# A change to a kernel

A Trainium2 kernel in raw Bass for eight cores. Each change is traced through the code before it is run; then its result is given, and at the end why.

## The reference

~~~python
import jax, jax.numpy as jnp
from jax import lax
import numpy as np
D_MODEL = 1024
BATCH = 8
SEQ = 2048
DEPTH = 1
DEC_BATCH = 128
DEC_SEQ = 8
PAST_LEN = 16384
PAGE_SIZE = 128
D_A = D_MODEL
D_B = D_MODEL
K_A = 3
K_B = 31
PLE_DIM = 256
EPS = 1e-6
LN_EPS = 1e-5
SPLITS = [D_A, 2 * D_A, 3 * D_A, 4 * D_A,
          4 * D_A + D_B, 4 * D_A + 2 * D_B, 4 * D_A + 3 * D_B,
          4 * D_A + 3 * D_B + D_MODEL]
D_IN = 4 * D_A + 3 * D_B + 2 * D_MODEL
kernel_name = "hybrid_shortconv_conformer_conv_decoder_step"
def _rmsnorm(x, g):
    xf = x.astype(jnp.float32)
    y = xf * lax.rsqrt(jnp.mean(xf * xf, axis=-1, keepdims=True) + EPS)
    return (y * g.astype(jnp.float32)).astype(x.dtype)
def _layernorm(x, g, b):
    xf = x.astype(jnp.float32)
    mu = jnp.mean(xf, axis=-1, keepdims=True)
    xc = xf - mu
    var = jnp.mean(xc * xc, axis=-1, keepdims=True)
    y = xc * lax.rsqrt(var + LN_EPS) * g.astype(jnp.float32) + b.astype(jnp.float32)
    return y.astype(x.dtype)
def _causal_dwconv(x_ext, w):
    c = x_ext.shape[-1]
    return lax.conv_general_dilated(
        x_ext, w[:, None, :].astype(x_ext.dtype), window_strides=(1,), padding='VALID',
        dimension_numbers=('NWC', 'WIO', 'NWC'), feature_group_count=c)
def _layer(h, p, buf_a, buf_b, g_mix, w_in, w_conv_a, w_out_a, w_conv_b, b_conv_b,
           ln_g, ln_b, w_out_b, w_o, w_pe, g_ple, w_pg):
    u = _rmsnorm(h, g_mix)
    proj = jnp.einsum('ntd,de->nte', u, w_in)
    a_b, a_c, a_h, a_z, b_v, b_g, b_z, gate_a, gate_b = jnp.split(proj, SPLITS, axis=-1)
    s = a_c * a_h
    ext_a = jnp.concatenate([buf_a.astype(s.dtype), s], axis=1)
    ya = a_b * _causal_dwconv(ext_a, w_conv_a) * jax.nn.silu(a_z)
    ya = jnp.einsum('ntc,cd->ntd', ya, w_out_a)
    new_buf_a = ext_a[:, -(K_A - 1):]
    v = b_v * jax.nn.sigmoid(b_g)
    ext_b = jnp.concatenate([buf_b.astype(v.dtype), v], axis=1)
    c = _causal_dwconv(ext_b, w_conv_b) + b_conv_b
    yb = jax.nn.silu(_layernorm(c, ln_g, ln_b)) * jax.nn.silu(b_z)
    yb = jnp.einsum('ntc,cd->ntd', yb, w_out_b)
    new_buf_b = ext_b[:, -(K_B - 1):]
    m = jax.nn.sigmoid(gate_a) * ya + jax.nn.sigmoid(gate_b) * yb
    h = h + jnp.einsum('ntd,de->nte', m, w_o)
    pe = jnp.einsum('ntp,pd->ntd', p.astype(h.dtype), w_pe)
    pg = jax.nn.sigmoid(jnp.einsum('ntd,de->nte', _rmsnorm(h, g_ple), w_pg))
    h = h + pg * pe
    return h, new_buf_a, new_buf_b
def setup_inputs(seed: int = 0) -> dict:
    key = jax.random.key(seed)
    ks = jax.random.split(key, 24)
    f32 = jnp.float32
    def nrm(k, shape, scale):
        return jax.random.normal(k, shape, f32) * scale
    return {
        "x_prompt": nrm(ks[0], (BATCH, SEQ, D_MODEL), 1.0),
        "x_sample": nrm(ks[1], (DEC_BATCH, DEC_SEQ, D_MODEL), 1.0),
        "state_conv_a": nrm(ks[2], (DEPTH, DEC_BATCH, K_A - 1, D_A), 1.0),
        "state_conv_b": nrm(ks[3], (DEPTH, DEC_BATCH, K_B - 1, D_B), 0.5),
        "p_prompt": nrm(ks[4], (DEPTH, BATCH, SEQ, PLE_DIM), 1.0),
        "p_sample": nrm(ks[5], (DEPTH, DEC_BATCH, DEC_SEQ, PLE_DIM), 1.0),
        "g_mix": 1.0 + nrm(ks[6], (DEPTH, D_MODEL), 0.02),
        "w_in": nrm(ks[7], (DEPTH, D_MODEL, D_IN), D_MODEL ** -0.5),
        "w_conv_a": nrm(ks[8], (DEPTH, K_A, D_A), K_A ** -0.5),
        "w_out_a": nrm(ks[9], (DEPTH, D_A, D_MODEL), D_A ** -0.5),
        "w_conv_b": nrm(ks[10], (DEPTH, K_B, D_B), K_B ** -0.5),
        "b_conv_b": nrm(ks[11], (DEPTH, D_B), 0.02),
        "ln_g": 1.0 + nrm(ks[12], (DEPTH, D_B), 0.02),
        "ln_b": nrm(ks[13], (DEPTH, D_B), 0.02),
        "w_out_b": nrm(ks[14], (DEPTH, D_B, D_MODEL), D_B ** -0.5),
        "w_o": nrm(ks[15], (DEPTH, D_MODEL, D_MODEL), D_MODEL ** -0.5),
        "w_pe": nrm(ks[16], (DEPTH, PLE_DIM, D_MODEL), PLE_DIM ** -0.5),
        "g_ple": 1.0 + nrm(ks[17], (DEPTH, D_MODEL), 0.02),
        "w_pg": nrm(ks[18], (DEPTH, D_MODEL, D_MODEL), D_MODEL ** -0.5),
        "g_final": 1.0 + nrm(ks[19], (D_MODEL,), 0.02),
    }
def reference(x_prompt, x_sample, state_conv_a, state_conv_b, p_prompt, p_sample,
              g_mix, w_in, w_conv_a, w_out_a, w_conv_b, b_conv_b, ln_g, ln_b,
              w_out_b, w_o, w_pe, g_ple, w_pg, g_final):
    n_p = x_prompt.shape[0]
    hp, hs = x_prompt, x_sample
    na_p, nb_p, na_s, nb_s = [], [], [], []
    for i in range(DEPTH):
        lw = (g_mix[i], w_in[i], w_conv_a[i], w_out_a[i], w_conv_b[i], b_conv_b[i],
              ln_g[i], ln_b[i], w_out_b[i], w_o[i], w_pe[i], g_ple[i], w_pg[i])
        za = jnp.zeros((n_p, K_A - 1, D_A), hp.dtype)
        zb = jnp.zeros((n_p, K_B - 1, D_B), hp.dtype)
        hp, ba, bb = _layer(hp, p_prompt[i], za, zb, *lw)
        na_p.append(ba)
        nb_p.append(bb)
        hs, sa, sb = _layer(hs, p_sample[i], state_conv_a[i], state_conv_b[i], *lw)
        na_s.append(sa)
        nb_s.append(sb)
    y_prompt = _rmsnorm(hp, g_final)
    y_sample = _rmsnorm(hs, g_final)
    return (y_prompt, y_sample, jnp.stack(na_p), jnp.stack(nb_p), jnp.stack(na_s), jnp.stack(nb_s))
~~~

## The kernel

This version passes the check below. Parts that the changes do not touch are left out, as marked.

~~~python
import contextlib
import numpy as np
import concourse.bass as bass
import concourse.mybir as mybir
from concourse.bass_utils import run_bass_kernel_spmd
F32 = mybir.dt.float32
BF16 = mybir.dt.bfloat16
AF = mybir.ActivationFunctionType
ALU = mybir.AluOpType
D = 1024
NCH = 8
KB = 31
EPS = 1e-6
LN_EPS = 1e-5
NTOK = 2176
V_GMIX, V_GPLE, V_BCONV, V_LNG, V_LNB = 0, 8, 16, 24, 32
V_WCA = 40
NV = 64
NPH = 8
NBL = 256
NQ = 8
NLAG = 5
NWIN = 336
CHUNKS = [(0, 512), (512, 512), (1024, 512), (1536, 512), (2048, 128)]
class Sched:
# ... lines 26 to 32 left out
    def alias(self, new, old):
        got = set()
        for r in old:
            w = self.last_writer.get(r)
            if w is not None:
                got.add(w)
            got.update(self.readers.get(r, {}).values())
            got |= self.inherit.get(r, set())
        for r in new:
            self.inherit[r] = self.inherit.get(r, set()) | got
    def add(self, eng, fn, reads=(), writes=(), dma=None):
# ... lines 44 to 52 left out
        for r in writes:
            deps |= self.inherit.pop(r, set())
# ... lines 55 to 75 left out
        self.ops.append(dict(eng=eng, chan=chan, fn=fn, deps=keep, dma=dma, seq=seq,
# ... lines 77 to 80 left out
    def emit(self, final_wait_eng="sp"):
# ... lines 82 to 89 left out
        for o in ops:
            if o["signal"] and o["chan"] not in chans:
                chans.append(o["chan"])
        with contextlib.ExitStack() as st:
# ... lines 94 to 126 left out
            def _(e):
                run("pe", e)
            @block.scalar
            def _(e):
                run("act", e)
            @block.vector
            def _(e):
                run("dve", e)
            @block.gpsimd
            def _(e):
                run("pool", e)
            @block.sync
            def _(e):
                run("sp", e)
def build_program():
    nc = bass.Bass("TRN2", target_bir_lowering=False)
    def din(name, shape):
        return nc.dram_tensor(name, shape, F32, kind="ExternalInput").ap()
    def dout(name, shape):
        return nc.dram_tensor(name, shape, F32, kind="ExternalOutput").ap()
    x_d = din("x", [NTOK, D])
    pT_d = din("pT", [128, 2, NTOK])
    sa_d = din("sa", [128, NCH, 32])
    h8_d = din("h8", [NCH, 128, NQ, 80])
    sbh_d = din("sbh", [352, D])
    w_in = din("w_in", [72, 128, D])
    w_oa = din("w_oa", [8, 128, D])
    w_ob = din("w_ob", [8, 128, D])
    w_o = din("w_o", [128, NCH, D])
    w_pg = din("w_pg", [128, NCH, D])
    w_pe = din("w_pe", [128, 2, D])
    tw_d = din("tw", [128, NCH * NQ * NLAG * NPH])
    mask_d = din("mask", [128, 128])
    vecs_d = din("vecs", [128, NV])
    gfin_d = din("gfin", [128, D])
    ident_d = din("ident", [128, 128])
    y_d = dout("y", [NTOK, D])
    ncap_d = dout("nca_p", [128, NCH * 2])
    ncbp_d = dout("ncb_p", [128, NCH * 32])
    ncas_d = dout("nca_s", [128, NCH * 32])
    ncbs_new_d = dout("ncb_s_new", [128, NCH * 128])
# ... lines 168 to 174 stand in the diff
        SIZE = 229344 - BASE
        st.enter_context(nc.sbuf_tensor("arena", [128, SIZE - 64], mybir.dt.uint8))
        size_of = {F32: 4, BF16: 2}
        def at(name, shape, dt, off):
            n = size_of[dt]
            for s in shape[1:]:
                n *= s
            assert off % 32 == 0 and off + n <= SIZE - 64, (name, off, n)
            return nc.alloc_sbuf_tensor_at("t_" + name, shape, dt, offset=BASE + off)
        cur = [0]
        def take(n):
            o = cur[0]
            cur[0] += (n + 31) // 32 * 32
            return o
        def sb(name, shape, dt):
            n = size_of[dt]
            for s in shape[1:]:
                n *= s
            return at(name, shape, dt, take(n))
        o_uT = [take(8 * n * 2) for _, n in CHUNKS]
        uT = [at(f"uT{i}", [128, NCH, n], BF16, o_uT[i]) for i, (_, n) in enumerate(CHUNKS)]
        o_cb = take(NCH * NTOK * 4)
        cb = at("cb", [128, NCH, NTOK], F32, o_cb)
        cbb = cb.bitcast(BF16)
        vecs = sb("vecs", [128, NV], F32)
        idb = sb("idb", [128, 128], BF16)
        onesf = sb("onesf", [128, 128], F32)
        mask = sb("mask", [128, 128], BF16)
        mhalf = sb("mhalf", [128, 1], F32)
        epsc = sb("epsc", [128, 1], F32)
        o_hista = cur[0]
        hista = sb("hista", [128, NCH, 32], F32)
        ssq = sb("ssq", [128, 64], F32)
        msq = sb("msq", [128, 64], F32)
        rsd = sb("rsd", [128, 64], F32)
        vkeep = sb("vkeep", [128, NCH, 32], F32)
        vkeep_s = sb("vkeep_s", [128, NCH, 128], F32)
        skeep = sb("skeep", [128, NCH, 2], F32)
        skeep_s = sb("skeep_s", [128, NCH, 32], F32)
        o_acc = take(2 * NTOK * 4)
        accs = at("accs", [128, NTOK], F32, o_acc)
        accq = at("accq", [128, NTOK], F32, o_acc + NTOK * 4)
        wo_t = at("wo_t", [128, NCH, D], BF16, o_acc)
        NRING = 8
        ring = [sb(f"ring{i}", [128, NCH, 128], BF16) for i in range(NRING)]
        NTMP = 8
        tmp = [sb(f"tmp{i}", [128, 512], F32) for i in range(NTMP)]
# ... lines 222 to 228 stand in the diff
        NC8 = 4
# ... lines 230 to 237 stand in the diff
        sx = sb("sx", [128, 10, NBL], F32)
        sxf = sx.rearrange("p a m -> p (a m)")
        sexts = sb("sexts", [128, 160], F32)
        bzh = sb("bzh", [128, 512], F32)
        SX_RES = [f"sx{si}" for si in range(4)] + ["sxh", "sextsh", "sextsn", "bzh"]
        assert cur[0] <= o_X + 5120 + 4096 + 5440
        o_ya = cur[0]
        yaT = sb("yaT", [128, NCH, NTOK], BF16)
        YA_RES = [f"ya{j}_{si}" for j in range(NCH) for si in range(5)]
        cur[0] = max(cur[0], o_s2end)
        o_r4 = o_cb + 4 * NTOK * 4
        NXS = 6
        xs1 = [at(f"x1{i}", [128, D], F32, o_r4 + 4096 * i) for i in range(NXS)]
        NXB = 4
        xb1 = [at(f"xb1{i}", [128, D], BF16, o_r4 + 4096 * NXS + 2048 * i) for i in range(NXB)]
        X1_RES = [f"x1{i}" for i in range(NXS)] + [f"xb1{i}" for i in range(NXB)]
        wpg_t = at("wpg_t", [128, NCH, D], BF16, o_uT[0])
        A = [at(f"A{i}", [128, D], F32, o) for i, o in enumerate((o_uT[2], o_uT[2] + 4096, o_ya))]
        xb = [at(f"xb{i}", [128, D], BF16, o_uT[3] + 2048 * i) for i in range(2)]
        u2T = [at(f"u2T{i}", [128, NCH, 128], BF16, o_uT[3] + 4096 + 2048 * i) for i in range(2)]
        xs = [at(f"xs{i}", [128, D], F32, o) for i, o in enumerate((o_X, o_X + 4096, o_ya + 4096))]
        wpe_t = at("wpe_t", [128, 2, D], BF16, o_X + 8192)
        B = [at(f"B{i}", [128, D], F32, o_ya + 4096 * (2 + i)) for i in range(2)]
        yt = [at(f"yt{i}", [128, D], F32, o_ya + 4096 * (4 + i)) for i in range(2)]
        gfin = at("gfin", [128, D], F32, o_ya + 4096 * 6)
        pT = [at(f"pT{i}", [128, 2, 128], BF16, o_hista + 512 * i) for i in range(2)]
        ps = st.enter_context(nc.psum_tensor("ps", [128, 8, 512], F32))
        psb = ps.bitcast(BF16)
        S = Sched(nc)
        free_banks = list(range(8))
        def balloc():
            return free_banks.pop(0)
        def bfree(*bs):
            free_banks.extend(bs)
# ... lines 272 to 292 left out
        def sdma(out, in_, reads, writes, key):
            S.add("sp", lambda e: e.dma_start(out=out, in_=in_), reads=reads, writes=writes, dma=key)
        WL, WG = [], []
        def add_group(srcs):
            WG.append(list(range(len(WL), len(WL) + len(srcs))))
            for sap in srcs:
                WL.append((sap, len(WG) - 1))
# ... lines 300 to 308 left out
        for i, job in enumerate(late):
            weave.append(job)
            while n4 * len(late) < (i + 1) * len(s4_jobs) and n4 < len(s4_jobs):
                weave.append(s4_jobs[n4])
                n4 += 1
        seen = set()
        for kind, j, si in weave:
            if (kind, j) not in seen:
                seen.add((kind, j))
                add_group([wcol(2, j), wcol(1, j), wcol(3, j), wcol(0, j)] if kind == "a" else [wcol(6, j)])
# ... lines 319 to 324 left out
        def pump(maxn=8):
            n = 0
            while n < maxn and ring_free and wnext[0] < len(WL):
# ... lines 328 to 330 left out
                k = ring_free.pop(0)
# ... lines 332 to 338 left out
        def wdone(g):
            for t in WG[g]:
                ring_free.append(slot_of[t])
# ... lines 342 to 347 left out
        def proj(b, k_ring, si, o=0, n=None):
# ... lines 349 to 364 left out
        def vcol(off, j):
            return vecs[:, off + j:off + j + 1]
        TILES = [16] + list(range(16))
        def s1_load(i, reads=()):
            t = TILES[i]
            sdma(xs1[i % NXS][:], x_d[128 * t:128 * t + 128, :], reads, [f"x1{i % NXS}"], f"x1{i % NXS}")
# ... lines 371 to 375 left out
        sdma(vecs[:], vecs_d, [], ["vecs"], "vecs")
# ... lines 377 to 394 left out
        def s1_b(i):
# ... lines 396 to 403 left out
            S.add("dve", lambda e: e.tensor_tensor(
                out=uT[si][:, :, o:o + 128], in0=psb[:, b, :].rearrange("p (k t) -> p k t", t=128),
                in1=vecs[:, V_GMIX:V_GMIX + 8].unsqueeze(2).to_broadcast([128, NCH, 128]), op=ALU.mult),
                reads=[f"ps{b}", "vecs"], writes=[f"uT{t}"])
            bfree(b)
        vst_ctr = [0]
        vst_of = {}
        s2w = {}
        def vsd_store(j):
            pdma(vsd[j], vkeep_s[:, j, :], [f"vkeep_s{j}"], [f"vsd{j}"], f"vsd{j % 4}")
        def s2_proj(j, si, o=0, n=None):
            off, full = CHUNKS[si]
            n = n or full
            if j not in s2w:
                s2w[j] = wgroup()
            g, (kg, kv) = s2w[j]
            bg, bv = balloc(), balloc()
            proj(bg, kg, si, o, n)
            proj(bv, kv, si, o, n)
            tg = talloc()
            S.add("act", lambda e: e.activation(out=tmp[tg][:, 0:n], in_=ps[:, bg, 0:n], func=AF.Sigmoid),
                  reads=[f"ps{bg}"], writes=[f"tmp{tg}"])
            if si < 4:
                if o == 0:
                    vst_of[j, si] = vst_ctr[0] % NVST
                    vst_ctr[0] += 1
                q = vst_of[j, si]
                S.add("dve", lambda e: e.tensor_tensor(out=vst[q][:, o:o + n], in0=ps[:, bv, 0:n], in1=tmp[tg][:, 0:n],
                                                       op=ALU.mult),
                      reads=[f"ps{bv}", f"tmp{tg}"], writes=[f"vst{q}"])
                w = min(n, NBL)
                a0, a1 = (off + o + n - 1) // NBL - (n // w - 1), (off + o + n) // NBL
                if a1 > a0:
                    S.add("dve", lambda e: e.tensor_tensor(
                        out=vkeep[:, j, 4 * a0:4 * a1].rearrange("p (a m) -> p a m", m=4),
# ... lines 439 to 445 stand in the diff
                                                       op=ALU.mult),
                      reads=[f"ps{bv}", f"tmp{tg}"], writes=[f"vkeep_s{j}"])
                if j >= 4:
                    vsd_store(j)
            bfree(bg, bv)
# ... lines 451 to 464 stand in the diff
            S.add("dve", lambda e: e.tensor_tensor(
                out=Wp[w].rearrange("p a (c b) -> p a c b", b=NPH),
                in0=mask.rearrange("p (c b) -> p c b", b=NPH).unsqueeze(1).to_broadcast([128, 4 * NLAG, 16, NPH]),
                in1=tw[:, c0:c0 + 4 * NLAG, :].unsqueeze(2).to_broadcast([128, 4 * NLAG, 16, NPH]), op=ALU.mult),
                reads=["tw", "mask"], writes=[f"Wp{w}"])
        c8_ctr = [0]
        def conv_half(j, hh):
            s, w = j % 2, (2 * j + hh) % NWP
            for pr in range(2):
                b0, b1 = balloc2()
                for u, b in enumerate((b0, b1)):
                    qq = 2 * pr + u
                    q = 4 * hh + qq
                    for d in range(NLAG):
# ... lines 479 to 485 stand in the diff
                S.add("act", lambda e, b0=b0, b1=b1, x=x: e.activation(out=c8[x][:], in_=two(b0, b1, 0, NBL),
                                                                       func=AF.Copy),
                      reads=[f"ps{b0}", f"ps{b1}"], writes=[f"c8{x}"])
                S.add("act", lambda e, b0=b0, b1=b1, q0=q0: e.activation(out=c8s[s][:, q0:q0 + 2, :],
# ... lines 490 to 497 stand in the diff
        def w_next(k):
# ... lines 499 to 534 stand in the diff
                for b, a, nm in ((b1, accs, "accs"), (b2, accq, "accq")):
                    S.add("pe", lambda e, b=b, a=a, off=off, n=n: e.matmul(
                        ps[:, b, 0:n], lhsT=onesf[:], rhs=a[:, off:off + n], start=True, stop=True),
                        reads=["onesf", f"{nm}{si}"], writes=[f"ps{b}"])
                S.add("dve", lambda e, b1=b1, off=off, n=n: e.tensor_scalar(
                    out=accs[:, off:off + n], in0=ps[:, b1, 0:n], scalar1=1.0 / D, scalar2=None, op0=ALU.mult),
                    reads=[f"ps{b1}"], writes=[f"accs{si}"])
                tv = talloc()
                S.add("dve", lambda e, off=off, n=n, tv=tv: e.tensor_tensor(
                    out=tmp[tv][:, 0:n], in0=accs[:, off:off + n], in1=accs[:, off:off + n], op=ALU.mult),
                    reads=[f"accs{si}"], writes=[f"tmp{tv}"])
                S.add("dve", lambda e, b2=b2, off=off, n=n, tv=tv: e.scalar_tensor_tensor(
                    out=accq[:, off:off + n], in0=ps[:, b2, 0:n], scalar=1.0 / D, in1=tmp[tv][:, 0:n],
                    op0=ALU.mult, op1=ALU.subtract),
                    reads=[f"ps{b2}", f"tmp{tv}"], writes=[f"accq{si}"])
                bfree(b1, b2)
            for si, (off, n) in enumerate(CHUNKS):
                S.add("act", lambda e, off=off, n=n: e.activation(
                    out=accq[:, off:off + n], in_=accq[:, off:off + n], func=AF.Ln, bias=epsc[:, 0:1]),
                    reads=[f"accq{si}", "epsc"], writes=[f"accq{si}"])
                S.add("act", lambda e, off=off, n=n: e.activation(
                    out=accq[:, off:off + n], in_=accq[:, off:off + n], func=AF.Exp, scale=-0.5),
                    reads=[f"accq{si}"], writes=[f"accq{si}"])
            for si, (off, n) in enumerate(CHUNKS):
                S.add("dve", lambda e, off=off, n=n: e.scalar_tensor_tensor(
                    out=accs[:, off:off + n], in0=accs[:, off:off + n], scalar=-1.0, in1=accq[:, off:off + n],
                    op0=ALU.mult, op1=ALU.mult),
                    reads=[f"accs{si}", f"accq{si}"], writes=[f"accs{si}"])
        def taps(j, si, tz_ap, tz_res):
            off, n = CHUNKS[si]
            if si < 4:
                tp = [sxf[:, off + NBL * k:off + NBL * k + n] for k in range(3)]
                rr = ["sxh", "sx0"] if si == 0 else [f"sx{si - 1}", f"sx{si}"]
            else:
                tp = [sexts[:, 16 * k:16 * k + 128] for k in range(3)]
                rr = ["sextsh", "sextsn"]
            t2 = talloc()
            S.add("dve", lambda e: e.tensor_scalar(
                out=tmp[t2][:, 0:n], in0=tp[0], scalar1=vecs[:, V_WCA + 3 * j:V_WCA + 3 * j + 1], scalar2=None,
                op0=ALU.mult), reads=rr + ["vecs"], writes=[f"tmp{t2}"])
            for k in (1, 2):
                S.add("dve", lambda e, k=k: e.scalar_tensor_tensor(
                    out=tmp[t2][:, 0:n], in0=tp[k], scalar=vecs[:, V_WCA + 3 * j + k:V_WCA + 3 * j + k + 1],
                    in1=tmp[t2][:, 0:n], op0=ALU.mult, op1=ALU.add),
                    reads=rr + ["vecs", f"tmp{t2}"], writes=[f"tmp{t2}"])
            S.add("dve", lambda e: e.tensor_tensor(out=yaT[:, j, off:off + n], in0=tmp[t2][:, 0:n], in1=tz_ap,
                                                   op=ALU.mult),
                  reads=[f"tmp{t2}", tz_res], writes=[f"ya{j}_{si}"])
        s3w = {}
        def s3_job(j, si):
# ... lines 585 to 588 left out
            bh, bc, bz, bb = [balloc() for _ in range(4)]
# ... lines 590 to 595 left out
                  reads=[f"ps{bh}"], writes=[f"tmp{th}"])
            if si < 4:
                sdst, sres = sxf[:, 512 + off:512 + off + n], f"sx{si}"
            else:
                S.add("pool", lambda e: e.tensor_copy(out=sexts[:, 0:32], in_=hista[:, j, :]),
                      reads=["hista"], writes=["sextsh"])
                sdst, sres = sexts[:, 32:160], "sextsn"
            S.add("dve", lambda e: e.tensor_tensor(out=sdst, in0=ps[:, bc, 0:n], in1=tmp[th][:, 0:n], op=ALU.mult),
                  reads=[f"ps{bc}", f"tmp{th}"], writes=[sres])
            if si == 3:
                S.add("pool", lambda e: e.tensor_copy(out=sx[:, 0:2, 1:NBL], in_=sx[:, 8:10, 0:NBL - 1]),
                      reads=["sx3"], writes=["sxh"])
                S.add("pool", lambda e: e.tensor_copy(out=skeep[:, j, :].unsqueeze(2), in_=sx[:, 8:10, NBL - 1:NBL]),
                      reads=["sx3"], writes=[f"skeep{j}"])
            if si == 4:
                S.add("pool", lambda e: e.tensor_copy(out=skeep_s[:, j, :], in_=sexts[:, 128:160]),
                      reads=["sextsn"], writes=[f"skeep_s{j}"])
            tz = talloc()
            S.add("act", lambda e: e.activation(out=tmp[tz][:, 0:n], in_=ps[:, bz, 0:n], func=AF.Silu),
                  reads=[f"ps{bz}"], writes=[f"tmp{tz}"])
            if si == 3:
                zap, zres = bzh[:, 0:n], "bzh"
            else:
                zap, zres = tmp[tz][:, 0:n], f"tmp{tz}"
            S.add("dve", lambda e: e.tensor_tensor(out=zap, in0=ps[:, bb, 0:n], in1=tmp[tz][:, 0:n], op=ALU.mult),
                  reads=[f"ps{bb}", f"tmp{tz}"], writes=[zres])
            bfree(bh, bc, bz, bb)
            if si != 3:
                taps(j, si, zap, zres)
            if si == 2:
                taps(j, 3, bzh[:], "bzh")
        s4w, s4x = {}, {}
        def s4_pre(j, si):
            off, n = CHUNKS[si]
            tx = talloc()
# ... lines 631 to 637 stand in the diff
            S.add("act", lambda e: e.activation(
                out=tmp[tx][:, 0:n], in_=tmp[tx][:, 0:n], func=AF.Silu, scale=vcol(V_LNG, j), bias=vcol(V_LNB, j)),
                reads=[f"tmp{tx}", "vecs"], writes=[f"tmp{tx}"])
            s4x[j, si] = tx
        def s4_job(j, si):
            off, n = CHUNKS[si]
            if j not in s4w:
                s4w[j] = wgroup()
            g, (kz,) = s4w[j]
            pz = balloc()
            proj(pz, kz, si)
            if si == 4:
                wdone(g)
            tx, tb = s4x[j, si], talloc()
            S.add("act", lambda e: e.activation(out=tmp[tb][:, 0:n], in_=ps[:, pz, 0:n], func=AF.Silu),
# ... lines 653 to 659 stand in the diff
            off, n = CHUNKS[si]
            if j not in s5w:
                s5w[j] = wgroup()
            g, (kga, kgb, ka, kbb) = s5w[j]
            pga, pgb, pya, pyb = [balloc() for _ in range(4)]
            proj(pga, kga, si)
            proj(pgb, kgb, si)
            mm8(pya, ka, lambda k: yaT[:, k, off:off + n], lambda k: [f"ya{k}_{si}"], n)
            mm8(pyb, kbb, lambda k: cbb[:, k, 2 * off:2 * off + n], lambda k: [f"yb{k}_{si}"], n)
            if si == 4:
                wdone(g)
            ta, tb = talloc(), talloc()
            for p, t in ((pga, ta), (pgb, tb)):
                S.add("act", lambda e, p=p, t=t: e.activation(out=tmp[t][:, 0:n], in_=ps[:, p, 0:n], func=AF.Sigmoid),
                      reads=[f"ps{p}"], writes=[f"tmp{t}"])
            for p, t in ((pya, ta), (pyb, tb)):
                S.add("dve", lambda e, p=p, t=t: e.tensor_tensor(out=tmp[t][:, 0:n], in0=ps[:, p, 0:n],
                                                                 in1=tmp[t][:, 0:n], op=ALU.mult),
# ... lines 678 to 684 stand in the diff
            q = t % 3
            sdma(xs[q][:], x_d[128 * t:128 * t + 128, :], [], [f"xs{q}"], f"xs{q}")
        def s6_p(t):
            pdma(pT[t % 2][:], pT_d[:, :, 128 * t:128 * t + 128], [], [f"pT{t % 2}"], f"pT{t % 2}")
        def s6_A(t):
            si = 4 if t == 16 else t // 4
            o, n = CHUNKS[si]
            mcol = 2 * o + n + 128 * t - o
            q, x = t % 3, t % 2
            b0, b1 = balloc2()
            for h, b in enumerate((b0, b1)):
                for k in range(NCH):
                    S.add("pe", lambda e, h=h, b=b, k=k: e.matmul(
                        ps[:, b, :], lhsT=cbb[:, k, mcol:mcol + 128], rhs=wo_t[:, k, 512 * h:512 * h + 512],
                        start=(k == 0), stop=(k == NCH - 1)),
                        reads=[f"m{k}_{si}", f"wo{k // 4}"], writes=[f"ps{b}"])
            S.add("dve", lambda e: e.tensor_tensor(
                out=A[q].rearrange("p (h d) -> p h d", h=2), in0=two(b0, b1, 0, 512),
                in1=xs[q].rearrange("p (h d) -> p h d", h=2), op=ALU.add),
                reads=[f"ps{b0}", f"ps{b1}", f"xs{q}"], writes=[f"A{q}"])
            bfree(b0, b1)
            S.add("act", lambda e: e.activation(out=xb[x][:], in_=A[q][:], func=AF.Copy),
                  reads=[f"A{q}"], writes=[f"xb{x}"])
            s6[t] = rms_stats(A[q][:], [f"A{q}"], xs[q][:], [f"xs{q}"])
        def s6_B(t):
            x = t % 2
            b = balloc()
            for k in range(NCH):
                S.add("pe", lambda e, k=k: e.transpose(out=psb[:, b, k * 128:(k + 1) * 128],
                                                       in_=xb[x][:, k * 128:(k + 1) * 128], identity=idb[:]),
                      reads=[f"xb{x}", "idb"], writes=[f"ps{b}"])
            S.add("dve", lambda e: e.tensor_tensor(
                out=u2T[x][:], in0=psb[:, b, :].rearrange("p (k t) -> p k t", t=128),
                in1=vecs[:, V_GPLE:V_GPLE + 8].unsqueeze(2).to_broadcast([128, NCH, 128]), op=ALU.mult),
                reads=[f"ps{b}", "vecs"], writes=[f"u2T{x}"])
# ... lines 720 to 752 left out
        def s6_out(t):
            x = t % 2
            rs_ap, rs_res = s6["y", t]
            S.add("dve", lambda e: e.scalar_tensor_tensor(out=yt[x][:], in0=B[x][:], scalar=rs_ap, in1=gfin[:],
                                                          op0=ALU.mult, op1=ALU.mult),
                  reads=[f"B{x}", rs_res, "gfin"], writes=[f"yt{x}"])
            sdma(y_d[128 * t:128 * t + 128, :], yt[x][:], [f"yt{x}"], [], f"yt{x}")
        s1_a1(0)
        s1_a2(0)
        pump(2)
        s1_load(3, ["ring3"])
        s1_load(4, ["ring5"])
        s1_load(5, ["ring5"])
        s1_b(0)
        nxt = [1]
        s1_a1(1)
        def s1_step():
            i = nxt[0]
            if i < len(TILES):
                nxt[0] += 1
                s1_b(i)
                s1_a2(i + 1)
                s1_a1(i + 2)
        def piece(j, i):
            if i == 0:
                s2_proj(j, 4)
            else:
                s2_proj(j, 0, 128 * (i - 1), 128)
        FIRST = [(0, 0), (s1_b, 1), (1, 0), (0, 1), (1, 1), (s1_a1, 2), (2, 0), (s1_a2, 2), (2, 1), (s1_b, 2),
                 (s1_a1, 3), (0, 2), (1, 2), (s1_a2, 3), (2, 2), (s1_b, 3), (s1_a1, 4), (3, 0), (3, 1), (s1_a2, 4),
                 (s1_a1, 5), (3, 2)]
        s1_a2(1)
        for f, i in FIRST:
            if f in (0, 1, 2, 3):
                piece(f, i)
            else:
# ... lines 789 to 807 stand in the diff
                S.add("pool", lambda e: e.memset(epsc[:], LN_EPS), writes=["epsc"])
                for i in range(2):
                    S.add("pool", lambda e, i=i: e.memset(v8[i][:, :, 0:4], 0.0), writes=[f"v8{i}z"])
            if p == 2:
                for j in range(4):
                    vsd_store(j)
# ... lines 814 to 824 stand in the diff
            hk[0] += 1
            conv_half(j, h)
            if h == 0 and j >= 1:
                conv_back(j - 1)
            if h == 1 and j + 2 < NCH:
                pend.append(j + 2)
        def half_end(k):
# ... lines 832 to 861 stand in the diff
        s3_job(0, 3)
        conv_samples(7)
        for _ in range(2):
            half()
            half_end(hk[0] - 1)
        S.alias([f"ya{j}_{si}" for j in range(5) for si in range(5)], MID)
        S.alias([f"ya{j}_{si}" for j in range(5, 8) for si in range(5)], LATE)
# ... lines 869 to 874 stand in the diff
        s3_job(1, 3)
        acc(7)
        s3_job(1, 0)
        s3_job(1, 1)
        ln_stats()
        s3_job(1, 2)
        s3_job(1, 4)
        sdma(ncbp_d, vkeep.rearrange("p a b -> p (a b)"), [f"vkeep{j}" for j in range(NCH)], [], "o_ncbp")
        sdma(ncbs_new_d, vkeep_s.rearrange("p a b -> p (a b)"), [f"vkeep_s{j}" for j in range(NCH)], ["vkdone"], "o_ncbs")
        todo = weave[10:]
        for i, (kind, j, si) in enumerate(todo):
            if kind == "a":
                s3_job(j, si)
                if i + 1 < len(todo) and todo[i + 1][0] == "b":
                    s4_pre(*todo[i + 1][1:])
            else:
                s4_job(j, si)
                if i + 1 < len(todo) and todo[i + 1][0] == "b":
                    s4_pre(*todo[i + 1][1:])
        sdma(ncap_d, skeep.rearrange("p a b -> p (a b)"), [f"skeep{j}" for j in range(NCH)], [], "o_ncap")
        sdma(ncas_d, skeep_s.rearrange("p a b -> p (a b)"), [f"skeep_s{j}" for j in range(NCH)], [], "o_ncas")
        sdma(ncbs_hist_d, sbh_d, [], [], "o_hist")
        ACC = [f"acc{c}{si}" for c in "sq" for si in range(5)]
        S.alias(["wo0", "wo1"], ACC)
        S.alias(["wpe", "xs0", "xs1"], SX_RES)
        S.alias(["pT0", "pT1"], ["hista"])
        for j in range(NCH - 1):
            for si in range(5):
                s5_job(j, si)
            if j in (0, 1):
                pdma(wo_t[:, 4 * j:4 * j + 4, :], w_o[:, 4 * j:4 * j + 4, :], [], [f"wo{j}"], f"wo{j}")
            if j == 2:
                pdma(wpe_t[:], w_pe, [], ["wpe"], "wpe")
            if j == 5:
# ... lines 909 to 915 left out
        S.alias(["wpg0", "wpg1"], [f"uT{t}" for t in range(8)])
# ... lines 917 to 919 left out
        S.alias(["A0", "A1"], [f"uT{t}" for t in range(8, 12)])
        s5_job(j, 3)
        S.alias(["xb0", "xb1", "u2T0", "u2T1"], [f"uT{t}" for t in range(12, 16)])
        s6_A(0)
        s5_job(j, 4)
        S.alias(["A2", "xs2", "B0", "B1", "yt0", "yt1", "gfin"], YA_RES)
        sdma(gfin[:], gfin_d, [], ["gfin"], "gfin")
# ... lines 927 to 945 left out
def kernel(x_prompt, x_sample, state_conv_a, state_conv_b, p_prompt, p_sample,
# ... lines 947 to 952 left out
    vecs = np.zeros((128, NV), np.float32)
    vecs[:, V_GMIX:V_GMIX + 8] = fm(g_mix[0])
    vecs[:, V_GPLE:V_GPLE + 8] = fm(g_ple[0])
    vecs[:, V_BCONV:V_BCONV + 8] = fm(b_conv_b[0])
    vecs[:, V_LNG:V_LNG + 8] = fm(ln_g[0])
    vecs[:, V_LNB:V_LNB + 8] = fm(ln_b[0])
    vecs[:, V_WCA:V_WCA + 24] = f(w_conv_a[0]).reshape(3, 8, 128).transpose(2, 1, 0).reshape(128, 24)
    bylag = np.zeros((D, 7 + 40), np.float32)
    bylag[:, 7:7 + KB] = f(w_conv_b[0])[::-1].T
    tw = np.zeros((NCH * NQ, 16, NPH, NLAG * NPH), np.float32)
    for a in range(NPH):
        tw[:, :, a, :] = bylag[:, 7 - a:47 - a].reshape(NCH * NQ, 16, NLAG * NPH)
    tw = f(tw.reshape(NCH * NQ, 128, NLAG * NPH).transpose(1, 0, 2).reshape(128, -1))
# ... lines 966 to 971 left out
    def rows(w):
        return f(f(w).reshape(-1, 128, D).transpose(1, 0, 2))
    shared = dict(w_in=cols(w_in[0]), w_oa=cols(w_out_a[0]), w_ob=cols(w_out_b[0]), w_o=rows(w_o[0]),
                  w_pg=rows(w_pg[0]), w_pe=rows(w_pe[0]), tw=tw, mask=mask, vecs=vecs, gfin=gfin, ident=ident)
    def phases(a):
        return f(a).reshape(NBL, NPH, -1).transpose(1, 0, 2).reshape(NPH * NBL, -1)
# ... lines 978 to 981 left out
    for c in range(NC):
# ... lines 983 to 992 left out
        h8 = hist.reshape(16, 5, NPH, NCH, NQ, 16).transpose(3, 5, 2, 4, 0, 1)
        m["h8"] = f(h8.reshape(NCH, 128, NQ, 80))
        m["sbh"] = f(sbuf[s0:s0 + 16, 8:30].transpose(1, 0, 2).reshape(352, D))
        in_maps.append(m)
# ... lines 997 to 1000 left out
    def unphase(y):
        return y.reshape(NPH, NBL, D).transpose(1, 0, 2).reshape(NPH * NBL, D)
# ... lines 1003 to 1016 left out
~~~

## The check

Each version is built for the chip and then run in the instruction-level simulator with its race detector on. The run must end, and the outputs must be finite and agree with the reference within bounds. A version can fail by a data race, a semaphore race, a deadlock, NaN or inf, wrong values, a read of memory that it has not written, or a refusal by the build. The simulator fills memory that was never written with NaN and refuses most reads of bytes that still belong to an earlier tile.

## Change 1, to the kernel above

~~~diff
--- before.py
+++ after.py
@@ -168,7 +168,6 @@
     ncbs_hist_d = dout("ncb_s_hist", [352, D])
     vd = [nc.dram_tensor(f"vd{j}", [128, 2048], BF16, kind="Internal").ap() for j in range(NCH)]
     vsd = [nc.dram_tensor(f"vsd{j}", [128, 128], BF16, kind="Internal").ap() for j in range(NCH)]
-    cd = [nc.dram_tensor(f"cd{j}", [128, 2048], F32, kind="Internal").ap() for j in range(NCH)]
     csd = [nc.dram_tensor(f"csd{j}", [128, 128], F32, kind="Internal").ap() for j in range(NCH)]
     with contextlib.ExitStack() as st:
         BASE = 16512
@@ -222,7 +221,8 @@
         o_X = cur[0]
         tw = sb("tw", [128, NCH * NQ * NLAG, NPH], BF16)
         NVST = 4
-        vst = [sb(f"vst{i}", [128, 512], BF16) for i in range(NVST)]
+        vrow = sb("vrow", [128, NVST * 512], BF16)
+        vst = [vrow[:, 512 * i:512 * i + 512] for i in range(NVST)]
         v8 = [sb(f"v8{i}", [128, NQ, 340], BF16) for i in range(2)]
         NWP = 3
         Wp = [sb(f"Wp{i}", [128, 4 * NLAG, 128], BF16) for i in range(NWP)]
@@ -230,8 +230,8 @@
         c8 = [sb(f"c8{i}", [128, 2, NBL], F32) for i in range(NC8)]
         c8s = [sb(f"c8s{i}", [128, NQ, 16], F32) for i in range(2)]
         vs8 = [sb(f"vs8{i}", [128, NQ, 16], BF16) for i in range(2)]
-        EARLY = ["tw"] + [f"vst{i}" for i in range(NVST)] + [f"v80{c}" for c in "zph"]
-        MID = EARLY + [f"v81{c}" for c in "zph"] + [f"Wp{i}" for i in range(NWP)]
+        EARLY = ["tw"] + [f"vst{i}" for i in range(NVST)] + [f"v80{c}" for c in "zph"] + [f"v80p{q}" for q in range(NQ)]
+        MID = EARLY + [f"v81{c}" for c in "zph"] + [f"v81p{q}" for q in range(NQ)] + [f"Wp{i}" for i in range(NWP)]
         LATE = MID + [f"c8{i}" for i in range(NC8)] + [f"c8s{i}" for i in range(2)] + [f"vs8{i}" for i in range(2)]
         o_s2end = cur[0]
         cur[0] = o_X
@@ -439,7 +439,7 @@
                         in0=ps[:, bv, 0:n].rearrange("p (a m) -> p a m", m=w)[:, :, w - 4:w],
                         in1=tmp[tg][:, 0:n].rearrange("p (a m) -> p a m", m=w)[:, :, w - 4:w], op=ALU.mult),
                         reads=[f"ps{bv}", f"tmp{tg}"], writes=[f"vkeep{j}"])
-                if o + n == full:
+                if o + n == full and j < 7:
                     sdma(vd[j][:, off:off + full], vst[q][:], [f"vst{q}"], [f"vd{j}_{si}"], f"vst{q}")
             else:
                 S.add("dve", lambda e: e.tensor_tensor(out=vkeep_s[:, j, :], in0=ps[:, bv, 0:n], in1=tmp[tg][:, 0:n],
@@ -451,14 +451,23 @@
         def conv_load(j):
             s = j % 2
             pdma(v8[s][:, :, 260:340], h8_d[j], [], [f"v8{s}h"], f"v8{s}h")
-            sdma(v8[s][:, :, 4:260], vd[j].rearrange("c (a m) -> (c a) m", m=NBL).rearrange("(q r) m -> r q m", r=128),
-                 [f"vd{j}_{si}" for si in range(4)], [f"v8{s}p"], f"v8{s}p")
+            if j < 7:
+                sdma(v8[s][:, :, 4:260], vd[j].rearrange("c (a m) -> (c a) m", m=NBL).rearrange("(q r) m -> r q m", r=128),
+                     [f"vd{j}_{si}" for si in range(4)], [f"v8{s}p"], f"v8{s}p")
+            else:
+                for q in range(NQ):
+                    sdma(v8[s][:, q, 4:260], vrow[16 * q:16 * q + 16, :].rearrange("c (a m) -> c a m", m=NBL),
+                         [f"vst{i}" for i in range(NVST)], [f"v8{s}p"] if q == 0 else [f"v8{s}p{q}"], f"v8{s}p{q}")
+        def vs_load(j):
+            s = j % 2
             sdma(vs8[s][:], vsd[j].rearrange("c (a m) -> (c a) m", m=16).rearrange("(q r) m -> r q m", r=128),
                  [f"vsd{j}"], [f"vs8{s}"], f"vs8{s}")
         def conv_samples(j):
             s = j % 2
             S.add("dve", lambda e: e.tensor_copy(out=v8[s][:, :, 264:340:5], in_=vs8[s][:]),
                   reads=[f"vs8{s}"], writes=[f"v8{s}h"])
+            if j + 2 < NCH:
+                vs_pend.append(j + 2)
         def w_build(j, hh):
             w = (2 * j + hh) % NWP
             c0 = (j * NQ + 4 * hh) * NLAG
@@ -479,7 +488,7 @@
                         S.add("pe", lambda e, b=b, qq=qq, q=q, d=d: e.matmul(
                             ps[:, b, 0:NWIN], lhsT=Wp[w][:, qq * NLAG + d, :], rhs=v8[s][:, q, 4 - d:4 - d + NWIN],
                             start=(d == 0), stop=(d == NLAG - 1)),
-                            reads=[f"Wp{w}", f"v8{s}z", f"v8{s}p", f"v8{s}h"], writes=[f"ps{b}"])
+                            reads=[f"Wp{w}", f"v8{s}z", f"v8{s}p", f"v8{s}p{q}", f"v8{s}h"], writes=[f"ps{b}"])
                 x = c8_ctr[0] % NC8
                 c8_ctr[0] += 1
                 q0 = 4 * hh + 2 * pr
@@ -490,8 +499,10 @@
                                                                          in_=two(b0, b1, 260, NWIN, 5), func=AF.Copy),
                       reads=[f"ps{b0}", f"ps{b1}"], writes=[f"c8s{s}"])
                 bfree(b0, b1)
-                rows = cd[j].rearrange("c (b m) -> (c b) m", m=NBL).rearrange("(q r) m -> r q m", r=128)
-                sdma(rows[:, q0:q0 + 2, :], c8[x][:], [f"c8{x}"], [f"cd{j}_{q0}"], f"c8{x}")
+                for u in range(2):
+                    p0 = 16 * (q0 + u)
+                    sdma(cb[p0:p0 + 16, j, 0:2048].rearrange("c (b m) -> c b m", m=NBL), c8[x][:, u, :],
+                         [f"c8{x}"], [f"cq{j}_{q0 + u}"], f"c8{x}{u}")
             if hh == 1:
                 sdma(csd[j].rearrange("c (b m) -> (c b) m", m=16).rearrange("(q r) m -> r q m", r=128), c8s[s][:],
                      [f"c8s{s}"], [f"csd{j}"], f"c8s{s}")
@@ -499,36 +510,38 @@
             if NWP <= k < 2 * NCH:
                 w_build(k // 2, k % 2)
         def conv_back(j):
-            if j == 4:
-                S.alias([f"c{q}_{si}" for q in range(4, 8) for si in range(5)], X1_RES)
-            sdma(cb[:, j, 0:2048], cd[j], [f"cd{j}_{q}" for q in (0, 2, 4, 6)], [f"c{j}_{si}" for si in range(4)],
-                 f"cb{j % 2}")
             sdma(cb[:, j, 2048:NTOK], csd[j], [f"csd{j}"], [f"c{j}_4"], f"cbs{j % 2}")
-        def acc(j):
+        def crow(j, si):
+            return [f"c{j}_4"] if si == 4 else [f"cq{j}_{q}" for q in range(NQ)]
+        def acc_s(j):
             for a, b, sis in ((0, 1024, (0, 1)), (1024, NTOK, (2, 3, 4))):
                 if j == 0:
                     S.add("dve", lambda e, a=a, b=b: e.tensor_scalar(
                         out=accs[:, a:b], in0=cb[:, j, a:b], scalar1=vcol(V_BCONV, j), scalar2=None, op0=ALU.add),
-                        reads=[f"c{j}_{si}" for si in sis] + ["vecs"], writes=[f"accs{si}" for si in sis])
+                        reads=sum((crow(j, si) for si in sis), ["vecs"]), writes=[f"accs{si}" for si in sis])
                 else:
                     S.add("dve", lambda e, a=a, b=b: e.scalar_tensor_tensor(
                         out=accs[:, a:b], in0=cb[:, j, a:b], scalar=vcol(V_BCONV, j), in1=accs[:, a:b],
                         op0=ALU.add, op1=ALU.add),
-                        reads=[f"c{j}_{si}" for si in sis] + [f"accs{si}" for si in sis] + ["vecs"],
+                        reads=sum((crow(j, si) for si in sis), ["vecs"]) + [f"accs{si}" for si in sis],
                         writes=[f"accs{si}" for si in sis])
+        def acc_q(j):
             for si, (off, n) in enumerate(CHUNKS):
                 if j == 0:
                     S.add("act", lambda e, off=off, n=n: e.activation(
                         out=accq[:, off:off + n], in_=cb[:, j, off:off + n], func=AF.Square, bias=vcol(V_BCONV, j)),
-                        reads=[f"c{j}_{si}", "vecs"], writes=[f"accq{si}"])
+                        reads=crow(j, si) + ["vecs"], writes=[f"accq{si}"])
                     continue
                 tq = talloc()
                 S.add("act", lambda e, off=off, n=n, tq=tq: e.activation(
                     out=tmp[tq][:, 0:n], in_=cb[:, j, off:off + n], func=AF.Square, bias=vcol(V_BCONV, j)),
-                    reads=[f"c{j}_{si}", "vecs"], writes=[f"tmp{tq}"])
+                    reads=crow(j, si) + ["vecs"], writes=[f"tmp{tq}"])
                 S.add("dve", lambda e, off=off, n=n, tq=tq: e.tensor_tensor(
                     out=accq[:, off:off + n], in0=accq[:, off:off + n], in1=tmp[tq][:, 0:n], op=ALU.add),
                     reads=[f"tmp{tq}", f"accq{si}"], writes=[f"accq{si}"])
+        def acc(j):
+            acc_s(j)
+            acc_q(j)
         def ln_stats():
             for si, (off, n) in enumerate(CHUNKS):
                 b1, b2 = balloc(), balloc()
@@ -631,7 +644,7 @@
             S.add("dve", lambda e: e.scalar_tensor_tensor(
                 out=tmp[tx][:, 0:n], in0=cb[:, j, off:off + n], scalar=vcol(V_BCONV, j), in1=accq[:, off:off + n],
                 op0=ALU.add, op1=ALU.mult),
-                reads=[f"c{j}_{si}", f"accq{si}", "vecs"], writes=[f"tmp{tx}"])
+                reads=crow(j, si) + [f"cr{j}_{si}", f"accq{si}", "vecs"], writes=[f"tmp{tx}"])
             S.add("dve", lambda e: e.tensor_tensor(
                 out=tmp[tx][:, 0:n], in0=tmp[tx][:, 0:n], in1=accs[:, off:off + n], op=ALU.add),
                 reads=[f"tmp{tx}", f"accs{si}"], writes=[f"tmp{tx}"])
@@ -653,7 +666,7 @@
                   reads=[f"ps{pz}"], writes=[f"tmp{tb}"])
             S.add("dve", lambda e: e.tensor_tensor(
                 out=cbb[:, j, 2 * off:2 * off + n], in0=tmp[tx][:, 0:n], in1=tmp[tb][:, 0:n], op=ALU.mult),
-                reads=[f"tmp{tx}", f"tmp{tb}"], writes=[f"yb{j}_{si}", f"c{j}_{si}"])
+                reads=[f"tmp{tx}", f"tmp{tb}"], writes=[f"yb{j}_{si}", f"cr{j}_{si}"])
             bfree(pz)
         s5w = {}
         def s5_job(j, si):
@@ -678,7 +691,7 @@
                       reads=[f"ps{p}", f"tmp{t}"], writes=[f"tmp{t}"])
             S.add("dve", lambda e: e.tensor_tensor(
                 out=cbb[:, j, 2 * off + n:2 * off + 2 * n], in0=tmp[ta][:, 0:n], in1=tmp[tb][:, 0:n], op=ALU.add),
-                reads=[f"tmp{ta}", f"tmp{tb}", f"c{j}_{si}"], writes=[f"m{j}_{si}"])
+                reads=[f"tmp{ta}", f"tmp{tb}", f"cr{j}_{si}"], writes=[f"m{j}_{si}"])
             bfree(pga, pgb, pya, pyb)
         s6 = {}
         def s6_x(t):
@@ -789,19 +802,20 @@
                 f(i)
         nxt[0] = 4
         PIECES = [(0, 256, 128, (0, 1, 0, 0)), (0, 384, 128, (1, 0, 1, 0))]
-        PIECES += [(1, 0, 256, (1, 0, 1, 0)), (1, 256, 256, (1, 1, 1, 1))]
-        PIECES += [(2, 0, 512, (1, 1, 1, 1)), (3, 0, 512, (0, 0, 0, 0))]
+        PIECES += [(c, o, 256, (1, 0, 1, 0)) for c in (1, 2, 3) for o in (0, 256)]
         builds = [(0, 0), (0, 1), (1, 0)]
         for p, (si, o, n, prep) in enumerate(PIECES):
             for j in range(4):
                 s2_proj(j, si, o, n)
-                if si == 3:
+                if si == 3 and o + n == 512:
                     wdone(s2w[j][0])
                 if prep[j]:
                     s1_step()
-                if si == 2 and builds:
+                if si == 3 and o == 0 and builds:
                     w_build(*builds.pop(0))
-                if si == 3 and 1 <= j < 3:
+                if si == 2 and o == 0 and j < 2:
+                    vs_load(j)
+                if si == 3 and o > 0 and 1 <= j < 3:
                     conv_load(j - 1)
             if p == 0:
                 S.add("pool", lambda e: e.memset(onesf[:], 1.0), writes=["onesf"])
@@ -814,11 +828,13 @@
                 pdma(mask[:], mask_d, [], ["mask"], "mask")
                 pdma(tw.rearrange("p a b -> p (a b)"), tw_d, [], ["tw"], "tw")
                 sdma(hista[:], sa_d, [], ["hista"], "hista")
+        S.alias([f"cq{q}_{g}" for q in range(4, 8) for g in range(NQ)] + [f"c{q}_4" for q in range(4, 8)], X1_RES)
         jobs = [(j, si) for j in range(4, 8) for si in (4, 0, 1, 2, 3)]
         halves = [(j, h) for j in range(NCH) for h in range(2)]
-        POS = [2, 3, 4, 6, 7, 8, 10, 11, 13, 14]
+        POS = [2, 3, 4, 5, 6, 7, 8, 9, 11, 13, 16, 18]
         hk = [0]
         pend = []
+        vs_pend = []
         def half():
             k = hk[0]
             j, h = halves[k]
@@ -832,30 +848,32 @@
             w_next(k + NWP)
             j, h = halves[k]
             if h == 1 and j >= 2:
-                acc(j - 2)
+                acc_s(j - 2)
+            if h == 0 and j >= 3:
+                acc_q(j - 3)
         owed = []
         for i, (j, si) in enumerate(jobs):
-            for c in range(5):
-                if POS[2 * c] == i:
+            for c in range(6):
+                if POS[2 * c] - (c > 0) == i:
                     conv_samples(c)
             s2_proj(j, si)
             if si == 3:
                 wdone(s2w[j][0])
+            while vs_pend and vs_pend[0] <= j:
+                vs_load(vs_pend.pop(0))
             while owed:
                 half_end(owed.pop(0))
-            while hk[0] < 10 and POS[hk[0]] == i:
+            while hk[0] < 12 and POS[hk[0]] == i:
                 owed.append(hk[0])
                 half()
             while pend and (pend[0] < j or (pend[0] == j and si == 3)):
                 conv_load(pend.pop(0))
             if i == len(jobs) - 3:
-                conv_samples(5)
-        for _ in range(4):
-            if hk[0] == 11:
                 conv_samples(6)
+        while owed:
+            half_end(owed.pop(0))
+        for _ in range(2):
             half()
-            while pend:
-                conv_load(pend.pop(0))
             half_end(hk[0] - 1)
         S.alias(SX_RES, EARLY)
         S.add("pool", lambda e: e.memset(sx[:, 0:2, 0:1], 0.0), writes=["sxh"])
@@ -869,6 +887,7 @@
         s3_job(0, 0)
         conv_back(7)
         s3_job(0, 1)
+        acc_q(5)
         acc(6)
         s3_job(0, 2)
         s3_job(0, 4)
~~~

### Trace

1. The diff, hunk by hunk.
- DRAM scratch `cd` is gone.
- `vst` becomes four slices of one `vrow` [128, 2048] BF16.
- `EARLY` and `MID` gain `v80p{q}` and `v81p{q}`.
- The store to `vd[j]` is skipped for j=7.
- `conv_load(7)` becomes eight SBUF-to-SBUF DMAs. `vs_load` is split off, and `conv_samples` queues the next one in `vs_pend`.
- The conv matmuls also read `v8{s}p{q}`.
- `c8` goes straight into `cb` by two DMAs, under `cq{j}_{q}`, keys `c8{x}{u}`.
- `conv_back` keeps only the sample part. `acc` is split into `acc_s` and `acc_q`, and their reads go through `crow`.
- `c{j}_{si}` becomes `cr{j}_{si}` in s4 and s5.
- `PIECES` uses 256-wide pieces, and w_build, vs_load and conv_load move.
- The X1 alias moves ahead of the jobs.
- `POS` has 12 entries, and the tail is reordered.

2. Space. `vrow` takes 4*512*2 = 4096 bytes, the same as four 1024-byte tiles, so nothing shifts and `cur[0] <= o_X + 5120 + 4096 + 5440` still holds.

3. Does the slot order give `conv_load(7)` its chunks in order? `vst_of` advances once per (j, si) at `o == 0`. The first four channels use 16 allocations, and j=4,5,6 use 12 more. So j=7 has counters 28..31, which are slots 0,1,2,3 for si 0..3. `vrow` therefore holds all 2048 columns of j=7 in order, and `reads=[vst0..vst3]` waits for the DVE writers. In the 256-wide pieces, each chunk gives j=0..3 one slot each, and the o=256 half reuses the same slot. No slot is taken twice while open.

4. Layout of that load. The old row index was c*8+a, with q*128+r, so c = 16q + r//8 and a = r%8. The new source `vrow[16*q:16*q+16, :]` as c, a, m flattens to the same r. The leading dim is the partition, and later dims step inside the row, which is what the Trainium skill's SBUF page requires. The destination [128, 256] holds the same 32768 elements. The shapes are 3-D against 2-D. Whether `dma_start` wants equal shapes is not on the printed lines. Sizes and flattened order agree, so this stays a residual risk.

5. Layout of the result. `c8[x][:, u, :]` is 128 rows of 256, and the target is partitions 16(q0+u)+c, columns b*256+m. Row r = c*8+b matches the old `cd` path. Both sides are F32, so there is no cast, as an SP-issued DMA needs. For q0=6, u=1 the target is partitions 112..127, in bounds.

6. Are the input tiles ready for narrower pieces? `nxt` starts at 4. Piece 0 steps to tile index 4, and piece 1 to 5 and 6. Piece (1,0) needs t=4,5, which are indices 5,6: done. It then makes 7,8 for (1,256). Going on, (3,0) needs 13,14, made in (2,256), and (3,256) needs 15,16, made in (3,0). Every piece is met exactly. The last two `s1_step` calls find nxt=17 and do nothing. For n=256, w=256, off=512, o=0 gives a0=2 and a1=3 in `vkeep`, which is right.

7. Scratch readiness. `vsd_store(0..3)`, mask and tw are at p=2. `vs_load(0)` and `vs_load(1)` are at p=4, and w_build at p=6. `conv_load(0)` runs at (3,256) after j=1, `conv_load(1)` after j=2, each after its own last `vd` store. Weight release now needs `o + n == 512`, so groups stay held until the last piece.

8. The jobs loop by hand, since `conv_samples(c)` must follow `conv_load(c)` and `vs_load(c)`.
- i=2: samples 0, vs_load 2, half 0.
- i=3: samples 1, vs_load 3, half 1, conv_load 2.
- i=5: samples 2, vs_load 4 (vsd4 stored at i=0), half 3, conv_load 3.
- i=7: samples 3, vs_load 5 (vsd5 at i=5), half 5, conv_load 4.
- i=9: half 7, conv_load 5 (si=3 just done).
- i=10: samples 4, vs_load 6 after its store in the same job.
- i=13: half 9. i=14: conv_load 6.
- i=15: samples 5, vs_load 7. i=16: half 10.
- i=17: samples 6. i=18: half 11. i=19: conv_load 7.
- After the loop: halves 12 and 13, samples 7, halves 14 and 15.

Each sample copy follows both of its loads, so the h8 DMA never lands last.

9. The weight ring. half_end(k) builds k+3. Half 12 needs half_end(9), done at i=14. Half 15 needs half_end(12), done in the tail. The last tw read, build 15, is in half_end(12), before `S.alias(SX_RES, EARLY)`.

10. Overwriting v81 in `conv_load(7)`. Suspicion: loads q=1..7 write only `v81p{q}`, so is the j=5 matmul protected? The matmul line lists both `v8{s}p` and `v8{s}p{q}`, and matmul q reads only `v8[s][:, q, ...]`, so the WAR holds per q. The older j=5 load under `v81p` precedes those matmuls. For j=7, matmul q reads its own `v81p{q}`, and q=0 reads `v81p`. Names without a writer carry no bytes.

11. sx over vrow. The eight DMAs read vst0..3 and are recorded before the alias. `alias` collects `self.readers.get(r, {}).values()`, so several readers per name are kept. The key of that dict is in left-out lines. If it is the channel, all eight DMAs count, and the two DMAs reading `c8{x}` likewise.

12. X1 staging under cb rows 4..7. The 32768 bytes of X1 fit within 34816. All s1 work is recorded before the alias (step 6), and the alias names cover every `cq4..7_*` and `c4..7_4`. The first such write is half 8.

13. Accumulation. acc_s(0..5) run at half_end 5,7,..,15, and acc_q(0..4) at half_end 6,8,..,14. Then acc_q(5), acc(6) and acc(7) run before `ln_stats`. Each j occurs once, in order. conv_back(j) precedes acc_s(j): conv_back(0) is at half 2 and acc_s(0) after half 5. conv_back(7) precedes acc(7).

14. The yb write over cb. It names `cr`, not `cq`, so are acc readers left unordered? acc_q(j) feeds `accq{si}` through a DVE add, then ln_stats, and s4_pre reads `accq{si}`. acc_s(j) feeds `accs{si}`, also read there. s4_pre reads `crow`, so all eight row DMAs have landed. s4_job's write uses the tx result of s4_pre, so every old access comes first. In s5 the m write reads `cr{j}_{si}`, whose writer is s4_job. Ordered.

15. Semaphores. Key `c8{x}{u}` is used again only after ACT rewrites `c8{x}`, which waits for both earlier readers. Keys `v81p{q}` are used once. `vs8{s}` is reloaded only after the copy that waited for it. Each SP wait depends on earlier recorded work, so no cycle forms.

16. PSUM. Each s2_proj and each pair in `conv_half` frees its banks before the next allocation, so `balloc2` finds eight free.

17. Weighing. No race, stale read or wrong index was found. The riskiest new access is `conv_load(7)` into v81 from live `vst` slots. It closes on the slot count 28..31 and on the matmul's `v8{s}p{q}` read. What remains is builder acceptance of unequal DMA shapes and the hidden reader bookkeeping. The forecast is a pass.

Verdict before the run: it passes the check (chance of passing: 84 in 100).

### Result

The version passed the check. It also gave the right result on a Trainium2 chip.

## Why change 1 passed

A near version produced NaN or inf:

~~~text
NonfiniteError: vsd6 has 16384 nan elements, 100%
~~~

From that version to this one:

~~~diff
--- before.py
+++ after.py
@@ -468,5 +468,5 @@
                   reads=[f"vs8{s}"], writes=[f"v8{s}h"])
             if j + 2 < NCH:
-                vs_load(j + 2)
+                vs_pend.append(j + 2)
         def w_build(j, hh):
             w = (2 * j + hh) % NWP
@@ -835,4 +835,5 @@
         hk = [0]
         pend = []
+        vs_pend = []
         def half():
             k = hk[0]
@@ -859,4 +860,6 @@
             if si == 3:
                 wdone(s2w[j][0])
+            while vs_pend and vs_pend[0] <= j:
+                vs_load(vs_pend.pop(0))
             while owed:
                 half_end(owed.pop(0))
~~~

The easiest place to break is the order between the store of channel j's sample values and their reload. In `conv_samples`, `vs_pend.append(j + 2)` only queues the reload. The loop reloads after `s2_proj(j, si)`, under `while vs_pend and vs_pend[0] <= j:`.

At i=10 the job is (6, 4). `conv_samples(4)` runs first, because `POS[8] - 1` is 10. Then `s2_proj(6, 4)` records `vsd_store(6)`, and only then is `vs_load(6)` recorded. Its read of `vsd6` therefore has a writer to depend on. At i=15 the same holds for channel 7.

The near version called `vs_load(j + 2)` inside `conv_samples`. At i=10 that read of `vsd6` was recorded before its store, so no dependency on the store could be found. The simulator fills unwritten memory with NaN, and the message counts 16384 elements, which is all of [128, 128]. Channels 2 to 5 escaped: `vsd2` and `vsd3` are stored at p=2, `vsd4` at i=0 for a load at i=5, and `vsd5` at i=5 for a load at i=7. Channel 7 has the same wrong order there, but no message shows it.

The rule comes from the code: a dependency reaches only writers already recorded.

The trace in hindsight. The forecast was right. Step 8 decided it: "vs_load 6 after its store in the same job" is exactly the order the near version lacked, and its schedule recounts correctly. Step 4 left open whether `dma_start` accepts the 3-D against 2-D shapes; the pass and the chip run settle that for these transfers. Step 11 rested on the left-out key of the `readers` dict, and step 16 on the left-out body of `balloc2`; the result is consistent with both but prints neither.

To carry over. When a change moves a reload of DRAM scratch into a helper called at the top of a pipelined loop, run the loop by hand for every channel and check that each store is recorded before its load; early channels can be safe while a later one meets its store in the same trip.
